# A change to a kernel

A Trainium2 kernel in raw Bass. Each change is traced through the code before it is run; then its result is given, and at the end why.

## The inputs

From the reference program:

~~~python
D_MODEL = 1024
BATCH = 1
SEQ = 512
DEPTH = 1
EPS = 1e-6
D_FF = 4 * D_MODEL
M_HEADS = 4
M_DV = D_MODEL // 8
M_DQK = M_DV // 2
M_CONV = 5
M_CHUNK = 128
A_HEADS = 4
A_NOPE = D_MODEL // 8
A_ROPE = D_MODEL // 16
A_DV = D_MODEL // 8
A_DH = A_NOPE + A_ROPE
Q_LORA = D_MODEL // 4
KV_LORA = D_MODEL // 8
ROPE_THETA = 10000.0
Q_BLOCK = 128
M_QK_W = M_HEADS * M_DQK
M_V_W = M_HEADS * M_DV
N_GATES = 4 * M_HEADS
D_MIX = M_HEADS * M_DV + A_HEADS * A_DV
IN_WIDTHS = (M_QK_W, M_QK_W, M_V_W, M_V_W, N_GATES, Q_LORA, KV_LORA, A_ROPE)
D_IN = M_QK_W * 2 + M_V_W * 2 + N_GATES + Q_LORA + KV_LORA + A_ROPE
ATTN_HEADS = 4
QK_DIM = 64
V_DIM = 2 * QK_DIM
ATTN_WIDTH = ATTN_HEADS * V_DIM
ROPE_DIM = QK_DIM // 4
ROPE_THETA_2 = 500000.0
HYENA_WIDTH = D_MODEL // 2
HYENA_ORDER = 2
FILTER_BANDS = 16
FILTER_EMB = 2 * FILTER_BANDS + 1
FILTER_HIDDEN = 64
DECAY_TARGET = 1e-2
FAST_DECAY_PCT = 0.3
SLOW_DECAY_PCT = 1.5
Q_COLS = ATTN_HEADS * 2 * QK_DIM
V_COLS = ATTN_WIDTH
def setup_inputs(seed=0):
    out = dict(first_inputs(seed))
    for name, value in second_inputs(seed + 1).items():
        if name != "x":
            out[name + "_2"] = value
    return out
def setup_inputs(seed=0):
    import zlib
    import numpy as np
    out = dict(_drawn_inputs(seed))
    spreads = {}
    factors = {'g_mix_norm': 3.462,
     'conv_b': 24.017,
     'g_mlstm_out': 5.836,
     'g_cq': 8.0,
     'g_ckv': 8.0,
     'g_q': 8.0,
     'g_k': 8.0,
     'g_ffn_norm': 2.9,
     'norm1_g_2': 6.399,
     'short_conv_b_2': 8.0,
     'q_norm_g_2': 8.0,
     'k_norm_g_2': 23.219,
     'lambda_q1_2': 42.627,
     'lambda_k1_2': 23.628,
     'lambda_q2_2': 7.674,
     'lambda_k2_2': 200.0,
     'subln_g_2': 200.0,
     'filt_b1_2': 8.0,
     'filt_b2_2': 8.0,
     'filt_b3_2': 8.0,
     'filt_freq_2': 8.0,
     'norm2_g_2': 15.886}
    for name, (base, spread) in spreads.items():
        noise = np.random.default_rng([zlib.crc32(name.encode()), seed]).standard_normal(out[name].shape)
        drawn = base * np.exp(spread * noise) if base else spread * noise
        out[name] = __import__('jax').numpy.asarray(drawn.astype(out[name].dtype))
    for name, factor in factors.items():
        out[name] = (out[name] * factor).astype(out[name].dtype)
    return out
~~~

## The kernel

This version passes the check below. Parts that the changes do not touch are left out, as marked.

~~~python
import collections
import itertools
from contextlib import ExitStack
import numpy as np
import concourse.bass as bass
from concourse import mybir
from concourse.alu_op_type import AluOpType as ALU
F = mybir.dt.float32
R = mybir.dt.float32r
I32 = mybir.dt.int32
ACT = mybir.ActivationFunctionType
AX = mybir.AxisListType.X
P = 128
EPS = 1e-6
CHUNK = 2048
SMALL = [
    ("ident", 128), ("mfw", 128), ("mbw", 128), ("iota", 64),
    ("gmix", 8), ("gcq", 2), ("gckv", 1), ("gffn", 8), ("n1", 8), ("n2", 8),
# ... lines 19 to 25 stand in the diff
for _n, _c in SMALL:
    SOFF[_n] = (_o, _c)
    _o += _c
NSMALL = _o
class Line:
# ... lines 31 to 33 left out
    def step(self, *key):
        self.n += 1
        if key:
            self.at[key] = (self.name, self.n)
        return self.sems[self.name], 1
    def also(self, *key):
        self.at[key] = (self.name, self.n)
    def wait_ge(self, *key):
        if not self.final and key not in self.at:
            return
        name, v = self.at[key]
        if v > self.passed.get(name, 0):
            self.e.wait_ge(self.sems[name], v)
            self.passed[name] = v
# ... lines 48 to 53 left out
    def wait_ge_all(self, what, but=""):
        for name in ("pe", "dve", "act", "pool"):
            if name != but:
                self.wait_ge(what, name)
def view(v, *shape):
    k = "abcde"[:len(shape)]
    return v.rearrange("p (" + " ".join(k) + ") -> p " + " ".join(k),
                       **{x: y for x, y in zip(k[:-1], shape[:-1])})
class Tile:
    def __init__(self, src, shape, lo):
        self.src, self.shape, self.lo = src, shape, lo
        self.slot = self.high = self.before = self.high_before = self.high_after = None
def col_tiles(w, c0, nt, lo="gg"):
    return [Tile(w[:, c0 + j * P:c0 + (j + min(2, nt - j)) * P].rearrange("(k p) n -> p k n", p=P),
                 [P, 8, min(2, nt - j) * P], lo) for j in range(0, nt, 2)]
def row_tiles(w, c0, n, nk, k0=0, lo="gg"):
    return [Tile(w[(k0 + s) * P:(k0 + s + 4) * P, c0:c0 + n].rearrange("(k p) n -> p k n", p=P), [P, 4, n], lo)
            for s in range(0, nk, 4)]
def branch_tile(w, j0):
    return Tile(w[:, j0 * P:(j0 + 2) * P].rearrange("(k p) n -> p k n", p=P), [P, 4, 256], "gg")
def expert_tiles(w, e):
    return [Tile(w[e, s * 256:(s + 1) * 256, :].rearrange("(k p) n -> p k n", p=P), [P, 2, 1024], None)
            for s in range(4)]
NS, NB = 6, 3
class Weights:
    def __init__(self, I):
        W, W2 = I["w_in"][0], I["w_in_2"][0]
        self.wg = [Tile(I["wg"], [P, 8, P], "vv")]
        self.qk = col_tiles(W, 0, 4)
        self.v, self.o, self.ck = row_tiles(W, 512, 512, 8), row_tiles(W, 1024, 512, 8), row_tiles(W, 1552, 448, 8)
        self.uq = [Tile(I["w_uq"][0].rearrange("(k p) n -> p k n", p=P), [P, 2, 768], None)]
        self.ukv = [Tile(I["w_ukv"][0], [P, 1024], None)]
        self.out1 = [row_tiles(I["w_out"][0], n * 512, 512, 8) for n in range(2)]
        self.ff1 = [col_tiles(I["w_ff1"][0], h * 2048, 16) for h in range(2)]
        self.ff2 = [[row_tiles(I["w_ff2"][0], n * 512, 512, 16, 16 * h) for n in range(2)] for h in range(2)]
        self.filt = [Tile(I["filt"], [65, 768], None)]
        self.fout = [Tile(I["fout"], [P, 1024], None)]
        self.tabF, self.tabI = [Tile(I["tabF"], [P, 2048], None)], [Tile(I["tabI"], [P, 2048], None)]
        self.hy = col_tiles(W2, 1536, 8)
        self.hy2 = col_tiles(W2, 2560, 4)
        self.qkv2 = [row_tiles(W2, n * 512, 512, 8) for n in range(3)]
# ... lines 95 to 101 stand in the diff
        t += self.fout + self.hy + self.tabF + self.tabI + self.hy2 + self.qkv2[0] + self.qkv2[1] + self.qkv2[2]
        for jp in range(4):
            t += self.gt[jp][0] + self.gt[jp][1] + self.br[jp]
        t += self.out2[0] + self.out2[1] + self.router + self.ex["w_gate", 0]
        for e in range(16):
# ... lines 107 to 114 left out
        self.place()
    def place(self):
        held = [self.filt[0], self.fout[0], self.tabF[0], self.tabI[0]]
        freed = [x for x in self.all if x not in held]
        freed.insert(freed.index(self.ff2[1][1][-1]) + 1, held[0])
        i = freed.index(self.qkv2[0][1]) + 1
        freed[i:i] = held[1:]
        slots, highs = [(s, None) for s in range(3)], [(h, None) for h in range(2)]
        split = [x for x in freed if x.lo]
        queue = split[:]
        for x in (x for x in self.all if x.lo):
            while not highs:
                y = queue.pop(0)
                highs.append((y.high, y))
                if y is self.o[1]:
                    highs.append((2, None))
            x.high, x.high_before = highs.pop(0)
            if x.high_before:
                x.high_after = ("used", x.high_before.n)
            elif x.high == 2:
                self.opened, x.high_after = x, ("mm", "bo", 15)
        last = split[-NB:]
        for x in self.all:
            while not slots:
                y = freed.pop(0)
                used = ("used", y.n)
                slots.append((y.slot, used))
                if y is self.o[1]:
                    slots += [(s, ("mm", "qR", 3)) for s in range(3, NS)]
# ... lines 144 to 150 stand in the diff
    def follow(self, x):
        return [y for y in self.all if y.high_before is x]
def program(nc, I, out, at, final):
    ctx = ExitStack()
    with ctx:
        def sb(name, shape, dt=F):
# ... lines 157 to 169 left out
        def place(off, n, shape=None, dt=F):
            assert off + n <= LW, (off + n, LW)
            v = nc.alloc_sbuf_tensor_at(f"m{next(names)}", [P, n], dt, offset=base + 4 * off)[:, :]
            return v if shape is None else view(v, *shape)
        top = [0]
        def A(n, shape=None, dt=F):
            o = top[0]
            top[0] += (n + 7) // 8 * 8
            return place(o, n, shape, dt)
        banks = [ctx.enter_context(nc.psum_tensor(f"bank{i}", [P, 512], F)) for i in range(8)]
        def sm(name, a=0, b=None, rows=P):
            o, c = SOFF[name]
            return small[0:rows, o + a:o + (c if b is None else b)]
        ident = sm("ident")
        for n in ("pe", "dve", "act", "pool", "in_small", "in_ident", "in_pos", "in_n2", "stored"):
# ... lines 185 to 197 stand in the diff
        slot_hi = [place(o, CHUNK, dt=R) for o in high_at]
        def cut(v, shape):
            v = v[0:shape[0], 0:int(np.prod(shape[1:]))]
            return view(v, *shape[1:]) if len(shape) == 3 else v
        for x in w.all:
            x.raw = cut(slot_x[x.slot], x.shape)
            if x.lo:
                x.h, x.l = cut(slot_hi[x.high], x.shape), cut(slot_lo[x.slot], x.shape)
        def half(x, q):
            m = x.shape[1] // 2
            return slice(q * m, (q + 1) * m)
        top[0] = BASE
        yT = A(4096, (8, 512))
        CK = A(1792, (4, 448))
        mark_b1 = top[0]
        pad = A(1032)
        pad4 = view(pad, 2, 516)
# ... lines 215 to 220 left out
        mark_u = top[0]
        u1 = (A(4096, (8, 512), R), A(4096, (8, 512), R))
        xn1 = place(mark_b1, 4096, (4, 1024))
# ... lines 224 to 233 left out
        top[0] = mark_u
# ... lines 235 to 265 left out
        top[0] = BASE
# ... lines 267 to 276 left out
        top[0] = BASE
# ... lines 278 to 285 left out
        assert top[0] == hid0
        hidT = hid[0]
        wfo = w.fout[0].raw
        tabF = w.tabF[0].raw.rearrange("p (s q j k) -> p s q j k", s=2, q=2, j=2)
        tabI = w.tabI[0].raw.rearrange("p (s q k j) -> p s q k j", s=2, q=2, k=2)
        top[0] = mark_b2
# ... lines 292 to 301 left out
        top[0] = mark_b2 + 2048
        gt0 = place(mark_b2, 2048, (4, 512))
        oyh = (A(4096, (8, 512), R), A(4096, (8, 512), R))
        mg = (place(mark_b2 - 2048, 4096, (8, 512), R), A(4096, (8, 512), R))
        gates = (gt0, A(2048, (4, 512)))
# ... lines 307 to 324 stand in the diff
        OT = [A(512, dt=R) for _ in range(4)]
        AF, PO = A(64, (4, 16)), A(64, (4, 16))
        gc = A(16)
        HS = [A(512, (8, 64)) for _ in range(2)]
        XI = place(BASE, 2048, (8, 4, 64))
        GU = A(1024, (2, 512))
        assert top[0] <= LW8 - 3 * CHUNK
        def line(e, name):
            return Line(e, name, sems, at, final)
        def sync(e):
            s = line(e, "sp")
            for i in range(4):
                e.dma_start(X[:, i, :], I["x"][0, i * P:(i + 1) * P, :]).then_inc(sems[f"in_x{i}"], 16)
                at["x", i] = (f"in_x{i}", 16)
            e.dma_start(small[:, P:NSMALL], I["small"][:, P:NSMALL]).then_inc(sems["in_small"], 16)
            at["small",] = ("in_small", 16)
            loads = collections.Counter()
            for x in w.all:
                if x is w.out2[1][0]:
                    s.wait_ge("used", w.br[3][1].n)
# ... lines 345 to 351 stand in the diff
                loads[x.slot] += 16
                e.dma_start(x.raw, x.src).then_inc(sems[f"slot{x.slot}"], 16)
                at["w", x.n] = (f"slot{x.slot}", loads[x.slot])
            for i in range(4):
                s.wait_ge("X4", i, 0)
# ... lines 357 to 359 left out
        ps = {}
        def tensor(e):
            p = line(e, "pe")
            holder, turn = [None] * 8, collections.Counter()
            def take(*key, of=tuple(range(8))):
                b = of[turn[of] % len(of)]
                turn[of] += 1
                if holder[b]:
                    p.wait_ge("ev", *holder[b])
                holder[b] = key
                ps[key] = banks[b]
                return banks[b]
            def three(o, lh, ll, rh, rl, first, last):
                e.matmul(o, lh, rh, start=first, stop=False)
                e.matmul(o, ll, rh, start=False, stop=False)
                return e.matmul(o, lh, rl, start=False, stop=last)
            def flip(o, a):
                k = a.shape[0]
                return e.transpose(o, a, ident[0:k, 0:k])
# ... lines 379 to 382 left out
            def norm_turn(N, xn, rows=None):
                bs = [take("nT", N, k) for k in range(8)]
                for i in range(4):
# ... lines 386 to 390 left out
                    for k in range(8):
                        r = flip(bs[k][:, i * P:(i + 1) * P], xn[:, i, k * P:(k + 1) * P])
                        if i == 3:
                            r.then_inc(*p.step("T", N, k))
            def ft_tile(key, x, j0, u, N, fresh=False):
                m = x.shape[2] // P
                bs = [take(*key, j0 + j) for j in range(m)]
                for q in range(2):
                    p.wait_ge("lo", x.n, q)
# ... lines 400 to 413 left out
            def tf_tile(key, x, s, n, u, nk, ready):
# ... lines 415 to 419 left out
                if s + 4 < nk:
                    for q in range(2):
                        p.wait_ge("lo", x.n, q)
                        for i in range(4):
                            tf_part(x, s, q, i, bs[i], n, u, nk).then_inc(*p.step())
                else:
                    p.wait_ge("lo", x.n, 0)
                    p.wait_ge("lo", x.n, 1)
# ... lines 428 to 443 left out
            for k in range(8):
                p.wait_ge("lo", x.n, k // 4)
# ... lines 446 to 479 left out
            for z, T in (("1", T1), ("2", T2)):
                b = take("colT", z)
                p.wait_ge("T" + z, "dve")
                p.wait_ge("T" + z, "act")
                flip4(b, lambda c: T[:, c * P:(c + 1) * P]).then_inc(*p.step("mm", "colT", z))
# ... lines 485 to 716 left out
            def gates_between():
                x = w.gt[0][0][0]
                for j in range(2):
                    b = take("gt", 0, j, of=(5,)) if j else take("gr", of=(5,))
                    for k in range(8):
                        p.wait_ge("lo", x.n, k // 4)
# ... lines 723 to 767 left out
            for jp in range(4):
# ... lines 769 to 771 left out
                for jj, z in ((0, 0), (0, 1), (1, 0), (1, 1)) if jp else ((0, 1), (1, 1), (0, 0), (1, 0)):
                    c, x = slice(jj * P, (jj + 1) * P), w.br[jp][z]
                    b = take("br", 2 * jp + jj, z)
                    p.wait_ge("lo", x.n, 0)
                    p.wait_ge("lo", x.n, 1)
                    for k in range(4):
                        p.wait_ge("oyh", 4 * z + k)
                        r = three(b[:, :], x.h[:, k, c], x.l[:, k, c], oyh[0][:, 4 * z + k, :], oyh[1][:, 4 * z + k, :],
                                  k == 0, k == 3)
                    r.then_inc(*p.step("mm", "br", 2 * jp + jj, z))
                    if jj:
                        p.also("used", x.n)
            p.mark("branch")
            def ready_mg(s):
                for k in range(4):
                    p.wait_ge("mg", s + k)
            for n in range(2):
                tf(("out2", n), w.out2[n], 512, mg, ready_mg)
# ... lines 790 to 807 stand in the diff
            for i in range(4):
                r = flip(b[0:16, i * P:(i + 1) * P], AF0[:, i, :])
            r.then_inc(*p.step("mm", "afT"))
            b = take("po")
            p.wait_ge("rank")
            for i in range(4):
                r = flip(b[:, i * 16:(i + 1) * 16], WR[0:16, i * P:(i + 1) * P])
            r.then_inc(*p.step("mm", "po"))
            p.mark("router")
# ... lines 817 to 830 stand in the diff
                b = take(name, ex, of=acc) if s == 0 else ps[name, ex]
                p.wait_ge("w", x.n)
                for c in range(2):
                    for n in range(2):
                        r = e.matmul(b[64 * n:64 * n + 64, :], act(2 * s + c), x.raw[:, c, n * 512:(n + 1) * 512],
                                     start=2 * s + c == 0, stop=2 * s + c == 7)
# ... lines 837 to 843 stand in the diff
                o2 = O2[ex % 2].rearrange("p i a b -> p i (a b)")
                if kind == "turn":
                    b = take("o2T", ex, of=side)
                    p.wait_ge("o2", ex)
                    flip4(b, lambda k: o2[:, k, :]).then_inc(*p.step("mm", "o2T", ex))
                elif kind == "weigh":
                    b = take("gc", ex, of=side)
                    p.wait_ge("o2", ex)
                    p.wait_ge("af2")
                    for k in range(4):
                        r = e.matmul(b[:, 0:1], o2[:, k, :], AF[:, k, ex:ex + 1], start=k == 0, stop=k == 3)
                    r.then_inc(*p.step("mm", "gc", ex))
                else:
                    bs = [take("sc", ex, i, n, of=side) for n in range(2)]
                    es = (ex,) if ex >= 14 else (ex - 1, ex)
                    for y in es:
                        p.wait_ge("el", y)
                        p.wait_ge("ev", "o2T", y)
                    for y in es:
                        for v in (EH, EL):
                            for n in range(2):
                                rows = slice(64 * n, 64 * n + 64)
                                r = e.matmul(bs[n][:, :], OT[y % 4][rows, i * P:(i + 1) * P], v[y % 2][rows, :],
                                             start=y == es[0] and v is EH, stop=y == es[-1] and v is EL)
                    r.then_inc(*p.step("mm", "sc", ex, i))
            def fold(ex):
                for z, name in enumerate(("gate", "up")):
# ... lines 871 to 888 stand in the diff
                    for s in range(4):
                        if s == 2:
                            fold(ex)
                        chunk("gate", ex + 1, s, tokens(ex + 1, s))
                        if left:
                            fill(left.pop(0))
                if ex == 14:
                    for s in range(4):
                        chunk("up", 15, s, tokens(15, s))
                        if left:
                            fill(left.pop(0))
                p.wait_ge("hs", ex)
                for s in range(4):
                    chunk("down", ex, s, lambda k: HS[ex % 2][:, k, :])
                    if ex == 14 and s == 1:
                        fold(15)
                    elif left:
                        fill(left.pop(0))
                for task in left:
                    fill(task)
            for task in scatters(15):
                fill(task)
# ... lines 911 to 915 left out
        def scalar(e):
            a = line(e, "act")
            def act(o, i, f, *key, scale=1.0, bias=0.0, **k):
                e.activation(o, i, f, bias=bias, scale=scale, **k).then_inc(*a.step(*key))
            def copy(o, i, *key):
                e.copy(o, i).then_inc(*a.step(*key))
# ... lines 922 to 930 left out
            def after(x):
                for y in w.follow(x):
                    round_halves(y)
# ... lines 934 to 949 left out
            def norm_out(N, hi, *keys):
                for k in keys:
                    a.wait_ge_all(k, but="pool")
                a.wait_ge("small")
                for k in range(8):
                    a.wait_ge("T", N, k)
                    act(hi[:, k, :], ps["nT", N, k][:, :], ACT.Copy, "uhi", N, k, scale=sm(N, k, k + 1))
            def evac(o, *key, part=lambda b: b[:, :]):
                a.wait_ge("mm", *key)
                copy(o, part(ps[key]), "ev", *key)
            e.dma_start(small[:, 0:P], I["small"][:, 0:P]).then_inc(sems["in_ident"], 16)
            at["ident",] = ("in_ident", 16)
            e.dma_start(posi[:, :], I["pos"]).then_inc(sems["in_pos"], 16)
# ... lines 963 to 1226 left out
            for od in range(2):
# ... lines 1228 to 1246 left out
                for c in range(4):
# ... lines 1248 to 1251 left out
                    act(y, zg[:, c, :].rearrange("p (t q) -> p q t", q=2), ACT.Copy, "sk", od, c,
                        scale=sm("skip", 4 * od + c, 4 * od + c + 1))
# ... lines 1254 to 1328 left out
            for jp in range(4):
# ... lines 1330 to 1337 left out
                for jj in range(2):
# ... lines 1339 to 1342 left out
                    copy(mg[0][:, j, :], tmpG[0], "mghi", j)
# ... lines 1344 to 1346 left out
            for n in range(2):
                after(w.out2[n][0])
                if n:
                    a.wait_ge("branch", "pe")
                    left_squares("n2", ("X3",), xn4)
                    for i in range(4):
                        a.wait_ge("X3", i, 1)
# ... lines 1354 to 1373 stand in the diff
                a.wait_ge("chunk", "gate", ex, 3)
                copy(GU[:, 0, :], ps["gate", ex][:, :], "ev", "gate", ex)
            def fill(task):
                kind, ex, i = task
                if kind == "turn":
                    if ex > 3:
                        y = ex - 4
                        y = y if y >= 14 else y | 1
                        a.wait_ge("mm", "sc", y, 3)
                    evac(OT[ex % 4], "o2T", ex)
            def fold(ex):
                if ex > 1:
                    a.wait_ge("chunk", "down", ex - 2, 3)
                a.wait_ge("mm", "fo", ex, 0)
                act(HS[ex % 2].rearrange("p (h c) t -> p c h t", h=2), view(ps["fo", ex, 0][:, :], 4, 2, 64), ACT.Silu,
                    "ev", "fo", ex, 0)
            for s in range(4):
                gather(0, s)
            fill(("turn", 0, 0))
            gate_out(0)
            for ex in range(16):
# ... lines 1395 to 1401 stand in the diff
                    for s in range(4):
                        if s == 2:
                            fold(ex)
                        if left:
                            fill(left.pop(0))
# ... lines 1407 to 1409 left out
                for task in left:
                    fill(task)
# ... lines 1412 to 1414 left out
                a.wait_ge("chunk", "down", ex, 3)
                a.wait_ge("ev", "gc", ex)
                act(EH[ex % 2], ps["down", ex][:, :], ACT.Copy, "eh", ex, scale=gc[:, ex:ex + 1])
        def vector(e):
            v = line(e, "dve")
            def tt(o, x, y, op, *key):
                e.tensor_tensor(o, x, y, op).then_inc(*v.step(*key))
            def ts(o, x, s1, s2, op0, op1, *key):
                if op1 is None:
                    e.tensor_scalar(o, x, s1, None, op0).then_inc(*v.step(*key))
                else:
                    e.tensor_scalar(o, x, s1, s2, op0, op1).then_inc(*v.step(*key))
# ... lines 1427 to 1432 left out
            def copy(o, x, *key):
                e.tensor_copy(o, x).then_inc(*v.step(*key))
            def fill_with(o, c, *key):
                e.memset(o, c).then_inc(*v.step(*key))
            def evac(o, *key, part=lambda b: b[:, :]):
                v.wait_ge("mm", *key)
                copy(o, part(ps[key]), "ev", *key)
# ... lines 1440 to 1446 left out
            def after(x):
                for y in w.follow(x):
                    rest_halves(y)
# ... lines 1450 to 1471 left out
            def norm_out(N, u, *keys):
                for k in keys:
                    v.wait_ge_all(k, but="pool")
                for k in range(8):
                    v.wait_ge("uhi", N, k)
                    stt(u[1][:, k, :], ps["nT", N, k][:, :], sm(N, k, k + 1), u[0][:, k, :].bitcast(F),
                        ALU.mult, ALU.subtract, "u", N, k)
                    v.also("ev", "nT", N, k)
# ... lines 1480 to 2049 left out
            for jp in range(4):
# ... lines 2051 to 2053 left out
                for jj in range(2):
                    j = 2 * jp + jj
                    for z in range(2):
# ... lines 2057 to 2060 left out
                        v.also("gate", j, z)
# ... lines 2062 to 2064 left out
                    tt(mg[1][:, j, :], tmpG[0], mg[0][:, j, :].bitcast(F), ALU.subtract, "mg", j)
# ... lines 2066 to 2068 left out
            for n in range(2):
                after(w.out2[n][0])
                if n:
                    left_means("n2")
                for i in range(4):
                    add_rows(("out2", n), ("X3",), n, i)
                    if n:
# ... lines 2076 to 2085 stand in the diff
            v.own()
            tt(AF0, lg, st[:, 320:324].unsqueeze(2).to_broadcast([P, 4, 16]), ALU.subtract, "af0")
            v.also("ev", "lgT")
            v.wait_ge("af1")
            red(st[:, 324:328], AF0, ALU.add)
# ... lines 2091 to 2093 left out
            tt(AF0, AF0, st[:, 324:328].unsqueeze(2).to_broadcast([P, 4, 16]), ALU.mult, "af")
            v.wait_ge("mm", "afT")
            copy(AR[0:16, :], ps["afT",][0:16, :], "ev", "afT")
            for r in range(8):
                src = WR if r else AR
# ... lines 2099 to 2101 left out
                e.match_replace(WR[0:16, :], m8[0:16, 8 * r:8 * r + 8], src[0:16, :], -1.0).then_inc(*v.step())
            v.own()
            tt(MK[0:16, :], WR[0:16, :], AR[0:16, :], ALU.not_equal)
            v.own()
            fill_with(AR[0:16, :], 1.0)
            v.own()
            e.tensor_tensor_scan(WR[0:16, :], AR[0:16, :], MK[0:16, :], 0.0, ALU.mult, ALU.add).then_inc(*v.step())
# ... lines 2109 to 2126 stand in the diff
                tt(O2[ex % 2], sm("iota").unsqueeze(1).unsqueeze(1).to_broadcast([P, 4, 2, 64]),
# ... lines 2128 to 2136 stand in the diff
                v.wait_ge("chunk", "up", ex, 3)
                copy(GU[:, 1, :], ps["up", ex][:, :], "ev", "up", ex)
            def fill(task):
                kind, ex, i = task
                if kind == "weigh":
                    evac(gc[:, ex:ex + 1], "gc", ex, part=lambda b: b[:, 0:1])
                elif kind == "scatter":
                    v.wait_ge("mm", "sc", ex, i)
                    for n in range(2):
                        d = X[:, i, n * 512:(n + 1) * 512]
                        if ex > 1:
                            v.wait_ge("X4", i, n)
                        tt(d, ps["sc", ex, i, n][:, :], d, ALU.add, "ev", "sc", ex, i, n)
                        v.also("X4", i, n)
            def fold(ex):
                hs = HS[ex % 2].rearrange("p (h c) t -> p c h t", h=2)
                v.wait_ge("mm", "fo", ex, 1)
                v.wait_ge("ev", "fo", ex, 0)
                tt(hs, view(ps["fo", ex, 1][:, :], 4, 2, 64), hs, ALU.mult, "ev", "fo", ex, 1)
                v.also("hs", ex)
# ... lines 2157 to 2173 stand in the diff
                    up_out(ex)
                    for s in range(4):
                        if s == 2:
                            fold(ex)
                        if left:
                            fill(left.pop(0))
                if ex == 14:
                    up_out(15)
                for s in range(4):
                    if ex == 14 and s == 1:
                        fold(15)
                    elif left:
                        fill(left.pop(0))
                for task in left:
                    fill(task)
                v.wait_ge("eh", ex)
                stt(EL[ex % 2], ps["down", ex][:, :], gc[:, ex:ex + 1], EH[ex % 2].bitcast(F), ALU.mult, ALU.subtract, "el", ex)
                v.also("ev", "down", ex)
            for task in scatters(15):
                fill(task)
        def gpsimd(e):
            g = line(e, "pool")
            def sub(o, x, y, *key):
                e.tensor_tensor(o, x, y, ALU.subtract).then_inc(*g.step(*key))
            def rest_halves(x):
                if x.lo:
# ... lines 2200 to 2204 left out
            def after(*xs):
                for x in xs:
                    for y in w.follow(x):
                        rest_halves(y)
# ... lines 2209 to 2223 left out
            e.tensor_tensor(KKn, KKn, st[:, 32:48].unsqueeze(2).to_broadcast([P, 16, 128]), ALU.mult).then_inc(*g.step("kn"))
# ... lines 2225 to 2231 left out
            e.tensor_tensor(H, H, st[:, 160:176].unsqueeze(2).to_broadcast([P, 16, 128]), ALU.mult).then_inc(*g.step())
# ... lines 2233 to 2247 left out
            for t, x in enumerate(w.hy):
                after(x)
                for i in ((0,), (1, 2), (3,), ())[t]:
                    g.wait_ge("ev", "flt", 0, i, 1)
                    sub(FS[:, 1, i, :], ZS[:, 1, i, :], ZS[:, 0, i, :], "fs", 0, i, "s")
# ... lines 2253 to 2260 left out
            for k in (4, 6):
                g.wait_ge("oyhi", k)
                sub(oyh[1][:, k, :], hyT[:, k - 4, :], oyh[0][:, k, :].bitcast(F), "oyh", k)
# ... lines 2264 to 2267 left out
                    after(*w.gt[jp][0])
                after(*w.gt[jp][1], *w.br[jp])
            g.mark("out2")
            after(*w.out2[0], *w.out2[1])
            g.wait_ge_all("out2")
# ... lines 2273 to 2282 stand in the diff
        def _(e):
            sync(e)
        @block.tensor
        def _(e):
            tensor(e)
        @block.scalar
        def _(e):
            scalar(e)
        @block.vector
        def _(e):
            vector(e)
        @block.gpsimd
        def _(e):
            gpsimd(e)
def small_operands(inp):
    f = np.float32
    a = np.zeros((P, NSMALL), f)
    def put(name, v, rows=P):
        o, c = SOFF[name]
        v = np.asarray(v, f)
        a[0:rows, o:o + c] = v.reshape(v.shape[0], -1)[0:rows] if v.ndim > 1 else np.broadcast_to(v, (rows, c))
    def colsof(v):
        return np.asarray(v).reshape(-1, P).T
    i = np.arange(P)
    put("ident", np.eye(P))
# ... lines 2308 to 2313 stand in the diff
        put(n, colsof(inp[k][0]))
    put("skip", colsof(inp["hyena_skip_2"][0]))
    put("convw", inp["conv_w"][0].reshape(5, 4, P).transpose(2, 1, 0))
    put("scw", inp["short_conv_w_2"][0].reshape(3, 12, P).transpose(2, 1, 0))
    fb = np.stack([inp["filt_b1_2"][0], inp["filt_b2_2"][0], inp["filt_b3_2"][0], inp["filt_freq_2"][0]], 1)
    put("fb", np.concatenate([fb, fb]))
    bg = inp["b_gates"][0].reshape(4, 4)
# ... lines 2321 to 2323 left out
    put("gkc", inp["g_k"][0][0:P, None])
    put("gq", inp["g_q"][0])
    put("gk", inp["g_k"][0])
    put("qn", inp["q_norm_g_2"][0])
    put("kn", inp["k_norm_g_2"][0])
    put("lam", np.concatenate([inp[k][0] for k in ("lambda_q1_2", "lambda_k1_2", "lambda_q2_2", "lambda_k2_2")]))
    put("invf", f(10000.0) ** (-np.arange(0, 64, 2, dtype=f) / f(64)))
    inv2 = f(500000.0) ** (-np.arange(0, 16, 2, dtype=f) / f(16))
    ang = np.arange(512, dtype=f)[:, None] * inv2[None]
    put("cos2", np.cos(ang).reshape(4, P, 8).transpose(1, 0, 2))
    put("sin2", np.sin(ang).reshape(4, P, 8).transpose(1, 0, 2))
    tp = permuted()
    put("tneg", (-(tp.astype(f) / f(511))).T)
    put("nz", (tp > 0).astype(f).T)
    lo, hi = np.log(1e-2) / 1.5, np.log(1e-2) / 0.3
    put("delta", np.abs(np.linspace(lo, hi, 512)).astype(f))
# ... lines 2340 to 2342 left out
def tables():
# ... lines 2344 to 2349 left out
    w = np.array(w).reshape(2, 2, 256, 256)
    fwd = w.reshape(2, 2, 2, P, 256).transpose(3, 0, 1, 2, 4)
    inv = w.transpose(0, 1, 3, 2).reshape(2, 2, 2, P, 256).transpose(3, 0, 1, 2, 4)
    return (np.ascontiguousarray(fwd.reshape(P, 2048), np.float32),
            np.ascontiguousarray(inv.reshape(P, 2048), np.float32))
def filter_operands(inp):
    f = np.float32
    a = np.zeros((65, 768), f)
    tp = permuted().reshape(-1).astype(f)
    bands = np.linspace(1e-4, 15, 16, dtype=f)
    ang = (f(2.0 * np.pi / 512) * tp[:, None]) * bands[None, :]
    a[0:33, 0:512] = np.concatenate([(tp / f(511))[:, None], np.cos(ang), -np.sin(ang)], 1).T
    a[0:33, 512:576] = inp["filt_w1_2"][0]
    a[0:64, 576:640] = inp["filt_w2_2"][0]
    a[0:64, 640:704] = a[0:64, 704:768] = inp["filt_w3_2"][0]
    return a
def operands(inp):
    r = {k: inp[k] for k in ("x", "w_in", "w_uq", "w_ukv", "w_out", "w_ff1", "w_ff2", "w_in_2",
                             "w_branch_attn_2", "w_branch_hyena_2", "w_out_2")}
    r["w_gate"], r["w_up"], r["w_down"] = inp["w_gate_2"], inp["w_up_2"], inp["w_down_2"]
    r["small"] = small_operands(inp)
    r["pos"] = np.ascontiguousarray(inp["positions"].reshape(4, P).T)
    g = inp["w_in"][0][:, 1536:1552].reshape(8, P, 4, 4)
    wg = np.zeros((P, 8, P), np.float32)
# ... lines 2374 to 2380 stand in the diff
    r["tabF"], r["tabI"] = tables()
    return r
def kernel(**inputs):
    import concourse.bacc as bacc
    from concourse.bass_utils import run_bass_kernel_spmd as run
    inp = {k: np.asarray(v) for k, v in inputs.items()}
    arrays = {f"in_{name}": np.ascontiguousarray(a) for name, a in operands(inp).items()}
    steps = {}
    for final in (False, True):
        nc = bacc.Bacc("TRN2", target_bir_lowering=False, num_devices=1)
        I = {name[3:]: nc.dram_tensor(name, a.shape, mybir.dt.from_np(a.dtype), kind="ExternalInput").ap()
             for name, a in arrays.items()}
        out = nc.dram_tensor("out_x", (1, 512, 1024), F, kind="ExternalOutput").ap()
        program(nc, I, out, steps, final)
    r = run(nc, [arrays], core_ids=[0])
    return r.results[0]["out_x"]
~~~

## The check

Each version is built for the chip and then run in the instruction-level simulator with its race detector on. The run must end, and the outputs must be finite and agree with the reference within bounds. A version can fail by a data race, a semaphore race, a deadlock, NaN or inf, wrong values, a read of memory that it has not written, or a refusal by the build. The simulator fills memory that was never written with NaN and refuses most reads of bytes that still belong to an earlier tile.

## Change 1, to the kernel above

~~~diff
--- before.py
+++ after.py
@@ -19,7 +19,7 @@
     ("convb", 4), ("convw", 20), ("subln", 1), ("scw", 36), ("scb", 12), ("skip", 8),
     ("fb", 4), ("bg", 1), ("gml", 4), ("gkc", 1),
     ("gq", 192), ("gk", 192), ("qn", 64), ("kn", 64), ("lam", 256),
-    ("invf", 32), ("cos2", 32), ("sin2", 32), ("tneg", 4), ("delta", 512), ("nz", 4),
+    ("invf", 32), ("cos2", 32), ("sin2", 32), ("tneg", 4), ("delta", 512), ("nz", 4), ("sel", 16),
 ]
 SOFF = {}
 _o = 0
@@ -95,7 +95,7 @@
         self.gt = [[col_tiles(W2, 3072 + o + jp * 256, 2) for o in (0, 1024)] for jp in range(4)]
         self.br = [[branch_tile(I[k][0], 2 * jp) for k in ("w_branch_attn_2", "w_branch_hyena_2")] for jp in range(4)]
         self.out2 = [row_tiles(I["w_out_2"][0], n * 512, 512, 8) for n in range(2)]
-        self.router = [Tile(I["w_router"], [P, 128], "vv")]
+        self.router = [Tile(I["w_router"], [P, 256], None)]
         self.ex = {(k, e): expert_tiles(I[k][0], e) for e in range(16) for k in ("w_gate", "w_up", "w_down")}
         t = self.wg + self.ck + self.qk + self.v + self.uq + self.ukv + self.o + self.out1[0] + self.out1[1]
         t += self.ff1[0] + self.ff2[0][0] + self.ff2[0][1] + self.ff1[1] + self.filt + self.ff2[1][0] + self.ff2[1][1]
@@ -144,7 +144,7 @@
                 if y in last:
                     slots.append((NS + y.high, used))
                 if y is self.out2[1][1]:
-                    slots += [(NS + NB, used), (NS + NB + 1, used), (NS + NB + 3, used)]
+                    slots += [(NS + NB + k, used) for k in (0, 1, 3, 4, 5)]
                 if y is self.router[0]:
                     slots.append((NS + NB + 2, ("router rows",)))
             x.slot, x.before = slots.pop(0)
@@ -185,13 +185,14 @@
             sem(n)
         for i in range(4):
             sem(f"in_x{i}")
-        for i in range(NS + NB + 4):
+        for i in range(NS + NB + 6):
             sem(f"slot{i}")
         w = Weights(I)
         LW8 = LW // 8 * 8
         BASE = (NS + NB) * CHUNK
         mark_e = BASE + 12288
-        slot_at = [i * CHUNK for i in range(NS + NB)] + [LW8 - 2 * CHUNK, LW8 - CHUNK, BASE + CHUNK, LW8 - 3 * CHUNK]
+        slot_at = [i * CHUNK for i in range(NS + NB)] + [LW8 - 2 * CHUNK, LW8 - CHUNK, BASE + CHUNK, LW8 - 3 * CHUNK,
+                                                         BASE + 4 * CHUNK, BASE + 5 * CHUNK]
         high_at = [(NS + i) * CHUNK for i in range(NB)]
         slot_x = [place(o, CHUNK) for o in slot_at]
         slot_lo = [place(o, CHUNK, dt=R) for o in slot_at[:NS]]
@@ -307,18 +308,15 @@
         tmpG = [A(512) for _ in range(2)]
         xn4 = place(BASE, 4096, (4, 1024))
         n2r = place(BASE + 12288, 1024)
-        top[0] = BASE + 4096
-        uh = A(4096, (4, 1024), R)
-        ul = A(4096, (4, 1024), R)
-        assert top[0] == mark_e
-        A(1024)
-        ulF = place(BASE + 8192, 4096, (4, 1024))
-        u4 = (A(4096, (8, 512), R), A(4096, (8, 512), R))
-        AF0, PO0 = A(64, (4, 16)), A(64, (4, 16))
-        AR, WR, MK = (place(BASE + 512 * i, 512) for i in range(3))
+        uR = place(BASE + 4096, 4096, (4, 1024))
+        top[0] = mark_e + 1024
+        u4 = A(4096, (8, 512))
+        AF0 = A(64, (4, 16))
+        top[0] += 4096
+        AR, WR, MK = (A(512) for _ in range(3))
         m8 = A(64)
         top[0] = mark_e
-        OH = A(1024, (4, 256), R)
+        OH = A(1024, (4, 4, 64))
         EH = [A(512, dt=R) for _ in range(2)]
         EL = [A(512, dt=R) for _ in range(2)]
         O2 = [A(512, (4, 2, 64)) for _ in range(2)]
@@ -345,7 +343,6 @@
                     e.dma_start(n2r, I["n2row"]).then_inc(sems["in_n2"], 16)
                     at["n2r",] = ("in_n2", 16)
                 if x.before == ("router rows",):
-                    s.wait_ge("used", w.router[0].n)
                     s.wait_ge("ulf", 3)
                 elif x.before:
                     s.wait_ge(*x.before)
@@ -790,18 +787,17 @@
             p.mark("out2")
             norm_turn("n2", xn4)
             x, b = w.router[0], take("lg")
-            p.wait_ge("lo", x.n, 0)
-            p.wait_ge("lo", x.n, 1)
+            p.wait_ge("w", x.n)
             for k in range(8):
-                c = slice(k * 16, (k + 1) * 16)
+                q = k % 4
                 p.wait_ge("u", "n2", k)
-                r = three(b[0:16, :], x.h[:, c], x.l[:, c], u4[0][:, k, :], u4[1][:, k, :], k == 0, k == 7)
+                r = e.matmul(b[32 * q:32 * q + 32, :], x.raw[:, 32 * k:32 * k + 32], u4[:, k, :], start=k < 4, stop=k > 3)
             r.then_inc(*p.step("mm", "lg"))
             p.also("used", x.n)
             b = take("lgT")
             p.wait_ge("ev", "lg")
             for i in range(4):
-                r = flip(b[:, i * 16:(i + 1) * 16], AR[0:16, i * P:(i + 1) * P])
+                r = e.matmul(b[:, i * 16:(i + 1) * 16], AR[:, i * P:(i + 1) * P], sm("sel"), start=True, stop=True)
             r.then_inc(*p.step("mm", "lgT"))
             b = take("afT")
             p.wait_ge("af")
@@ -817,14 +813,12 @@
             acc, side = (0, 1, 2), (3, 4, 5, 6, 7)
             def gather(e0, s):
                 p.wait_ge("pick", e0)
-                for i in range(4):
-                    p.wait_ge("ul", i)
-                b = take("ga", e0, s, of=side)
+                b, x0 = take("ga", e0, s, of=side), e0 % 4
                 for d in (2 * s, 2 * s + 1):
-                    for us in (uh, ul):
-                        for i in range(4):
-                            r = e.matmul(b[:, (d % 2) * 256:(d % 2 + 1) * 256], us[:, i, d * P:(d + 1) * P], OH[:, i, :],
-                                         start=i == 0 and us is uh, stop=i == 3 and us is ul)
+                    for i in range(4):
+                        p.wait_ge("ulf", i)
+                        r = e.matmul(b[:, (d % 2) * P:(d % 2 + 1) * P], uR[:, i, d * P:(d + 1) * P],
+                                     OH[:, i, x0:x0 + 2, :].rearrange("p x s -> p (x s)"), start=i == 0, stop=i == 3)
                 r.then_inc(*p.step("mm", "ga", e0, s))
             def chunk(name, ex, s, act):
                 x = w.ex["w_" + name, ex][s]
@@ -837,7 +831,7 @@
                 r.then_inc(*p.step("chunk", name, ex, s))
                 p.also("used", x.n)
             def tokens(ex, s):
-                p.wait_ge("ev", "ga", ex // 4 * 4, s)
+                p.wait_ge("ev", "ga", ex // 2 * 2, s)
                 return lambda k: XI[:, k, ex % 4, :]
             def fill(task):
                 kind, ex, i = task
@@ -871,18 +865,19 @@
                     b = take("fo", ex, z, of=side)
                     p.wait_ge("ev", name, ex)
                     flip4(b, lambda c: GU[:, z, c * P:(c + 1) * P]).then_inc(*p.step("mm", "fo", ex, z))
+            gather(0, 0)
             for s in range(4):
-                gather(0, s)
-            for s in range(4):
+                if s < 3:
+                    gather(0, s + 1)
                 chunk("gate", 0, s, tokens(0, s))
-                if s < 2:
-                    fill((("turn", "weigh")[s], 0, 0))
+            for kind in ("turn", "weigh"):
+                fill((kind, 0, 0))
             for ex in range(16):
                 left = fills(ex)
                 if ex < 15:
                     for s in range(4):
                         chunk("up", ex, s, tokens(ex, s))
-                        if ex % 4 == 3:
+                        if ex % 2:
                             gather(ex + 1, s)
                         elif left:
                             fill(left.pop(0))
@@ -1354,20 +1349,21 @@
                         right_squares("n2", i, xn4)
                 after(w.out2[n][1])
             a.mark("out2")
-            norm_out("n2", u4[0], "out2")
-            for i in range(4):
-                a.wait_ge("ulf", i)
-                copy(uh[:, i, :], ulF[:, i, :], "uh", i)
-            after(w.router[0])
+            a.wait_ge_all("out2", but="pool")
+            for k in range(0, 8, 2):
+                a.wait_ge("T", "n2", k)
+                act(u4[:, k, :], ps["nT", "n2", k][:, :], ACT.Copy, "u", "n2", k, scale=sm("n2", k, k + 1))
+                a.also("ev", "nT", "n2", k)
             a.wait_ge("af0")
             act(AF0, AF0, ACT.Exp, "af1")
             a.mark("router")
             a.wait_ge_all("router")
             def gather(e0, s):
                 if s % 2 == 0:
-                    if e0:
-                        a.wait_ge("chunk", "up", e0 - 1, s)
-                    evac(XI[:, 2 * s:2 * s + 2, :, :], "ga", e0, s, part=lambda b: view(b[:, :], 2, 4, 64))
+                    if e0 > 3:
+                        a.wait_ge("chunk", "up", e0 - 3, 3)
+                    evac(XI[:, 2 * s:2 * s + 2, e0 % 4:e0 % 4 + 2, :], "ga", e0, s,
+                         part=lambda b: view(b[:, 0:256], 2, 2, 64))
             def gate_out(ex):
                 if ex:
                     a.wait_ge("mm", "fo", ex - 1, 0)
@@ -1395,7 +1391,7 @@
                 left = fills(ex)
                 if ex < 15:
                     for s in range(4):
-                        if ex % 4 == 3:
+                        if ex % 2:
                             gather(ex + 1, s)
                         elif left:
                             fill(left.pop(0))
@@ -2076,10 +2072,13 @@
                         norm_halves("n2", i, xn4)
                 after(w.out2[n][1])
             v.mark("out2")
-            norm_out("n2", u4, "out2")
-            v.wait_ge("ulf", 3)
+            v.wait_ge_all("out2", but="pool")
+            for k in range(1, 8, 2):
+                v.wait_ge("T", "n2", k)
+                ts(u4[:, k, :], ps["nT", "n2", k][:, :], sm("n2", k, k + 1), None, ALU.mult, None, "u", "n2", k)
+                v.also("ev", "nT", "n2", k)
             v.wait_ge("mm", "lg")
-            copy(AR[0:16, :], ps["lg",][0:16, :], "ev", "lg")
+            copy(AR[:, :], ps["lg",][:, :], "ev", "lg")
             lg = view(ps["lgT",][:, 0:64], 4, 16)
             v.wait_ge("mm", "lgT")
             red(st[:, 320:324], lg, ALU.max)
@@ -2109,18 +2108,15 @@
             v.own()
             tt(WR[0:16, :], WR[0:16, :], MK[0:16, :], ALU.mult, "rank")
             v.wait_ge("mm", "po")
-            copy(PO0, view(ps["po",][:, 0:64], 4, 16), "ev", "po")
             v.mark("router")
             v.wait_ge_all("router")
-            copy(AF, AF0, "af2")
-            copy(PO, PO0)
+            copy(PO, view(ps["po",][:, 0:64], 4, 16), "ev", "po")
             v.own()
             def pick(e0):
-                if e0:
+                if e0 > 3:
                     v.wait_ge("mm", "ga", e0 - 4, 3)
-                for i in range(4):
-                    tt(OH[:, i, :].rearrange("p (x s) -> p x s", x=4), sm("iota").unsqueeze(1).to_broadcast([P, 4, 64]),
-                       PO[:, i, e0:e0 + 4].unsqueeze(2).to_broadcast([P, 4, 64]), ALU.is_equal, "pick", e0)
+                tt(OH[:, :, e0 % 4:e0 % 4 + 2, :], sm("iota").unsqueeze(1).unsqueeze(1).to_broadcast([P, 4, 2, 64]),
+                   PO[:, :, e0:e0 + 2].unsqueeze(3).to_broadcast([P, 4, 2, 64]), ALU.is_equal, "pick", e0)
             def spread(ex):
                 if ex > 1:
                     v.wait_ge("mm", "gc", ex - 2)
@@ -2128,9 +2124,10 @@
                    PO[:, :, ex].unsqueeze(2).unsqueeze(3).to_broadcast([P, 4, 2, 64]), ALU.is_equal, "o2", ex)
             def gather(e0, s):
                 if s % 2:
-                    if e0:
-                        v.wait_ge("chunk", "up", e0 - 1, s)
-                    evac(XI[:, 2 * s:2 * s + 2, :, :], "ga", e0, s, part=lambda b: view(b[:, :], 2, 4, 64))
+                    if e0 > 3:
+                        v.wait_ge("chunk", "up", e0 - 3, 3)
+                    evac(XI[:, 2 * s:2 * s + 2, e0 % 4:e0 % 4 + 2, :], "ga", e0, s,
+                         part=lambda b: view(b[:, 0:256], 2, 2, 64))
             def up_out(ex):
                 if ex:
                     v.wait_ge("mm", "fo", ex - 1, 1)
@@ -2157,17 +2154,18 @@
             pick(0)
             for s in range(4):
                 gather(0, s)
+            copy(AF, AF0, "af2")
             spread(0)
             fill(("weigh", 0, 0))
             for ex in range(16):
                 left = fills(ex)
                 if ex < 15:
                     spread(ex + 1)
-                if ex % 4 == 2 and ex < 14:
+                if ex % 2 == 0 and ex < 14:
                     pick(ex + 2)
                 if ex < 15:
                     for s in range(4):
-                        if ex % 4 == 3:
+                        if ex % 2:
                             gather(ex + 1, s)
                         elif left:
                             fill(left.pop(0))
@@ -2273,10 +2271,7 @@
             g.wait_ge("n2r")
             for i in range(4):
                 g.wait_ge("xn", "n2", i)
-                e.tensor_tensor(ulF[:, i, :], xn4[:, i, :], n2r, ALU.mult).then_inc(*g.step("ulf", i))
-            for i in range(4):
-                g.wait_ge("uh", i)
-                sub(ul[:, i, :], ulF[:, i, :], uh[:, i, :].bitcast(F), "ul", i)
+                e.tensor_tensor(uR[:, i, :], xn4[:, i, :], n2r, ALU.mult).then_inc(*g.step("ulf", i))
             g.mark("router")
         block = ctx.enter_context(nc.Block())
         @block.sync
@@ -2308,6 +2303,7 @@
     put("mfw", np.where(i[:, None] <= i[None, :], 0.0, -1e30))
     put("mbw", np.where(i[:, None] >= i[None, :], 0.0, -1e30))
     put("iota", np.arange(1, 65))
+    put("sel", i[:, None] % 32 == np.arange(16)[None, :])
     for n, k in (("gmix", "g_mix_norm"), ("gcq", "g_cq"), ("gckv", "g_ckv"), ("gffn", "g_ffn_norm"),
                  ("n1", "norm1_g_2"), ("n2", "norm2_g_2"), ("convb", "conv_b"), ("subln", "subln_g_2"),
                  ("scb", "short_conv_b_2"), ("gml", "g_mlstm_out")):
@@ -2374,7 +2370,9 @@
     for c, n in ((0, 0), (32, 2), (64, 1), (96, 3)):
         wg[:, :, c:c + 4] = g[:, :, n].transpose(1, 0, 2)
     r["wg"] = wg
-    r["w_router"] = np.ascontiguousarray(inp["w_router_2"][0].reshape(8, P, 16).transpose(1, 0, 2).reshape(P, 128))
+    wr = np.zeros((P, 8, 32), np.float32)
+    wr[:, :, 0:16] = inp["w_router_2"][0].reshape(8, P, 16).transpose(1, 0, 2)
+    r["w_router"] = wr.reshape(P, 256)
     r["filt"] = filter_operands(inp)
     r["fout"] = np.ascontiguousarray(inp["filt_w_out_2"][0].reshape(64, 2, 2, 512).transpose(2, 0, 1, 3).reshape(P, 1024))
     r["n2row"] = np.ascontiguousarray(np.broadcast_to(inp["norm2_g_2"], (P, 1024)))
~~~

### Trace

1. Hunks, in order.
- SMALL gains `sel` (16 columns).
- The router tile becomes [P,256] and loses its high and low halves.
- Slots 13 and 14 open after `out2[1][1]`. They sit at BASE+8192 and BASE+10240, with two more semaphores.
- `uR` replaces `uh`, `ul` and `ulF`. `u4` becomes one fp32 buffer. `AF0`, `AR`, `WR`, `MK` and `m8` move. `OH` becomes (4,4,64).
- Sync drops the wait on `used` router before slot 11.
- PE: logits go to four quadrants, then a `sel` matmul. The gather takes two experts in 256 columns. `tokens` uses `ex // 2 * 2`. The prologue is reordered and gathers run on odd `ex`.
- ACT and DVE split the `u4` columns, evacuate two experts at a time and use new XI waits. `AF` and `PO` copies move. `pick` is one instruction.
- Pool writes `uR` only.
- Host: `sel`, and a padded router.

2. Place list. The router leaves `split`, so `last` becomes out2[0][1], out2[1][0], out2[1][1]. Three highs rotate first-in first-out, so these three hold distinct highs, and no later tile has halves. Each freed high region carries the `used` of its own reader. This is consistent.

3. Slot 11 covers BASE+2048..BASE+4096, which is xn4 rows 2 and 3. PE transposes read them, and `ulf` 3 says nothing about PE. Is that a race? When the router is popped, `slots.append((y.slot, used))` runs first and slot 11 is appended next. The tile just before on the sync queue therefore waits `("used", router.n)`. That step comes after `mm lg`, hence after `norm_turn`. Sync passes its waits in order, so the removed wait is still implied.

4. Slots 13 and 14 cover BASE+8192..BASE+12288. `xn4` ends at BASE+4096, `uR` at BASE+8192, and `n2r` starts at BASE+12288. Earlier contents are branch and merge buffers. PE waited on `mg` and `oyh` before the out2 matmuls, and the slots wait for the last of those. The printed accesses leave no later reader there.

5. Logits. For k=0..3, `start` is true on partitions 0, 32, 64 and 96; k=4..7 accumulate. The Trainium skill's PSUM page makes zero regions bank × quadrant, so four open groups in one bank are independent. Output starts of 0/32/64/96 are legal. All 128 rows are written, with padded columns giving 0. `sel` has 1 where i%32 equals the column, so `AR.T @ sel` sums the four partials and drops rows 16–31. `sel` lies in `small[:, P:NSMALL]`; PE waits `ev lg` from DVE, which already used `small`. Values and ordering hold.

6. `u4`. ACT writes even k and DVE odd k, each from its own bank, each with `u` and `ev nT`. PE waits `u` per k, and `take("lg")` finds its `ev` key. Both engines keep the out2 waits. Closed.

7. Gather shapes. `OH[:, i, x0:x0+2, :]` is 128 contiguous columns, and bank columns (d%2)*128 match `view(b[:, 0:256], 2, 2, 64)` and the XI slice [P,2,2,64]. The fp32 operands agree on both sides. `pick` has three free dimensions, as O2's does.

8. Gather timing.
- e0=2: `pick(2)` at ex 0, gather at ex 1, other half of OH and XI.
- e0=4: `pick(4)` at ex 2 waits `ga 0,3`; evacuation at ex 3 waits `chunk up 1,3`, after both experts 0 and 1.
- e0=14: `pick(14)` at ex 12, gather at ex 13, waits up 11.
ex 15 gathers nothing. PE, ACT and DVE all test `ex % 2`, so the fill order stays matched. The body of `fills` is left out.

9. Prologue. PE needs `pick 0` and `ulf`, then alternates gathers and gate chunks. DVE evacuates s=1 and 3, then writes `af2`, then `o2 0`; PE fills afterwards. ACT's turn waits for that PE fill. No cycle. `AF0` lies inside OT[2], but its copy precedes `spread(2)`, which feeds the write of OT[2]. Closed.

10. Layout, with words counted per partition. BASE = 18432 and mark_e = 30720.
- u4: 31744..35840; AF0 to 35904. `top[0] += 4096` gives 40000.
- AR 40000..40512, WR 40512..41024, MK 41024..41536, m8 41536..41600.
The old code ended this group at mark_e+9408 = 40128, with AR, WR and MK down at BASE. Slots 12, 9 and 10 start at LW8−6144. The only assertion against that bound comes after GU, at mark_e+8336, so it does not cover this group.

11. Can LW8−6144 reach 41600, that is LW8 ≥ 47744? LW's definition is left out. The Trainium skill's SBUF page gives about 208 KiB usable per partition, which is 53248 words. X is resident throughout and must lie outside the LW area, since slots run to its end: 4096. `small` is 448+35+81+10+768+616+16 = 1974. That leaves at most 47178. `st`, indexed to 328, reduces it to about 46850. Slot 12 then starts at or below about 40706, so the end of WR and all of MK and m8 lie in it. The old group, ending at 40128, could still fit. Only a kernel that also used the descriptor scratch would have room.

12. Ordering of that overlap. Slot 12's load waits only for `used` out2[1][1], then writes a full 2048-word expert tile. DVE writes WR in `match_replace`, m8 and MK much later, after `lg` and `lgT`. Nothing in DVE's path waits for that load (PE waits `w` for the router tile, on another slot), and the load waits for nothing of DVE. The expert weights would also be overwritten before PE's `chunk` reads them. The two writes are unordered.

13. Weighing. The dataflow, waits and shapes of the rewritten router and gather close. The open fault is the skip that pushes WR, MK and m8 into slot 12, resting on a 208 KiB budget because LW is unseen. If it holds, the race is met on every schedule and precedes any wrong output. The forecast is a data race between the slot 12 load and DVE's ranking buffers.

Verdict before the run: it fails with a data race (chance of passing: 36 in 100).

### Result

The version failed with a data race.

~~~text
RaceCondition: Single-core race (core 0)
WRITE(m95_144) without proper synchronization with prior op WRITE(m12_61) that updates slot12 to 16, but this WRITE only waited on slot12 >= 0. The prior op is SDMA packets on HWDGE queue of SP (qSPDynamicHW) engines 0,1,2,3,4,5,6,7,8,9,10,11,12,13,14,15 (#100 on engine 0).
Prior Instruction I-346 :  SP DMACopy out=[dt.float32@m12_61_set:[[2048, 128], [1024, 2], [1, 1024]]] in=[dt.float32@in_w_gate_set+1572864:[[1024, 128], [131072, 2], [1, 1024]]] queue=qSPDynamicHW mode=Copy oob_is_err=True cce_op=AluOpType.bypass single_packet=False ant_dge_precooked=True  update:S[slot12]+=16
Current Instruction I-10807 : DVE TensorCopy wait:S[pe]>=693 out=[dt.float32@m95_144_set:[[512, 128], [1, 512]]] in=[dt.float32@bank4_set:[[512, 128], [1, 512]]]  update:S[dve]++1
~~~

## Trying a fix

Steps 10 to 12 found it. The write `m95_144` from `bank4` is the copy into `AR`, so already `AR`, at 40000 to 40512, overlaps `m12_61`, slot 12, and waits `slot12` >= 0. `top[0] += 4096` pushes the group there; a repair must lower it.

~~~diff
--- before.py
+++ after.py
@@ -313,5 +313,4 @@
         u4 = A(4096, (8, 512))
         AF0 = A(64, (4, 16))
-        top[0] += 4096
         AR, WR, MK = (A(512) for _ in range(3))
         m8 = A(64)
~~~

`AR`, `WR`, `MK` and `m8` now take 35904 to 37504, below 39056, where the assertion after `GU` keeps slot 12 out. They share words with `OT`, `AF`, `PO`, `gc` and `HS`, but those are written only after the "router" waits. The old `u4[1]` stood there, so its earlier contents are likely finished with. The remaining risk is a second fault in the new gather or slots 13 and 14, whose earlier tenants are partly left out. Chance of passing: 88 in 100.

The patched version passed the check.

The run confirms that removing `top[0] += 4096` ends the overlap; the patched version was not run on a chip. It cures the fault by layout, adds no wait and gives up no part of the change. Lowering the group was not the only possible repair, as the try has it: a wait that holds the slot 12 load until the ranking is done would also have ordered the writes. An assertion on `top[0]` after `m8` would guard this group too, since the one after `GU` does not. "Likely finished with" rested partly on left-out lines; the pass fits it, but the other hunks were not proven singly.

## Why change 1 failed

The rule is the message's: two writes to the same bytes need an order. Before the change `AR`, `WR` and `MK` stood at `BASE`, far below slot 12, and `m8` ended at 40128, also clear of it, though no printed assertion checked that. A chip could be harmed: the Trainium skill's page "Trainium Architecture — The Big Picture" calls unsynced concurrent access to the same memory a real hazard. Depending on when the load lands, part of the ranking data or of the expert's weights can be lost.

The trace in hindsight. Steps 10 to 12 decided it: the added 4096, the uncovered assertion and the unordered slot 12 load. The result settles the doubt over the unseen `LW`, which step 11 bounded from a 208 KiB budget: slot 12 starts below 40512, so `LW8` is under 46656.

Step 11's sums recount: `small` is 1974, 53248 − 4096 − 1974 is 47178, less 328 is 46850, less 6144 is 40706. Steps 11 to 13 name `WR`, `MK` and `m8`, which do overlap, but leave out `AR`, whose copy is the access reported.

Steps 4 and 8 rested partly on lines left out. The patched version passed, so no second fault showed.

To carry over. When scratch buffers are moved by hand-set offsets, add up the end of that group itself against every region that other work, such as a DMA load, may use with no order to it; an assertion taken after the offset is reset covers only the later group.
